# Ordering the tensor engine's gate/up matmuls against the readers of the previous chunk's PSUM banks in the feed-forward loop

A Trainium2 kernel in raw Bass, reviewed for correctness before it was run.

## The reference

~~~python
import math
import jax, jax.numpy as jnp
from jax import lax
import numpy as np
D_MODEL = 1024
BATCH = 1
SEQ = 256
DEPTH = 2
CONV_WIDTH = D_MODEL // 2
CONV_HEAD_DIM = 64
N_CONV_HEADS = CONV_WIDTH // CONV_HEAD_DIM
CONV_K = 3
SSM_WIDTH = D_MODEL - CONV_WIDTH
SSM_GROUP = 16
SSM_GROUPS = SSM_WIDTH // SSM_GROUP
SSM_STATE = 64
MIX_WIDTH = CONV_WIDTH + SSM_WIDTH
IN_COLS = 3 * CONV_WIDTH + SSM_WIDTH
D_FF = ((8 * D_MODEL // 3 + 127) // 128) * 128
PLE_DIM = 256
EPS = 1e-6
DT_MIN = 1e-3
DT_MAX = 1e-1
kernel_name = "hymba_style_conv_s5_macaron_trunk"
def rmsnorm(x, g):
    xf = x.astype(jnp.float32)
    xf = xf * lax.rsqrt(jnp.mean(xf * xf, axis=-1, keepdims=True) + EPS)
    return (xf * g.astype(jnp.float32)).astype(x.dtype)
def swiglu(u, w_gate, w_up, w_down):
    return (jax.nn.silu(u @ w_gate) * (u @ w_up)) @ w_down
def short_conv_group(z_b, z_c, z_v, conv_w, conv_b):
    v = z_c * z_v
    rhs = conv_w.astype(v.dtype)[:, None, :]
    y = lax.conv_general_dilated(
        v, rhs, window_strides=(1,), padding=[(CONV_K - 1, 0)],
        dimension_numbers=("NWC", "WIO", "NWC"), feature_group_count=CONV_WIDTH)
    return z_b * (y + conv_b.astype(v.dtype))
def s5_group(u_s, A_re, A_im, B_re, B_im, C_re, C_im, D, log_dt, glu_w, glu_b):
    f32 = jnp.float32
    bsz, L, _ = u_s.shape
    u = u_s.astype(f32).reshape(bsz, L, SSM_GROUPS, SSM_GROUP)
    ar, ai = A_re.astype(f32), A_im.astype(f32)
    dt = jnp.exp(log_dt.astype(f32))[:, None]
    mag = jnp.exp(ar * dt)
    ph = ai * dt
    lb_re, lb_im = mag * jnp.cos(ph), mag * jnp.sin(ph)
    nr, ni = lb_re - 1.0, lb_im
    den = ar * ar + ai * ai
    f_re = (nr * ar + ni * ai) / den
    f_im = (ni * ar - nr * ai) / den
    br, bi = B_re.astype(f32), B_im.astype(f32)
    bb_re = f_re[..., None] * br - f_im[..., None] * bi
    bb_im = f_re[..., None] * bi + f_im[..., None] * br
    bu_re = jnp.einsum("blgh,gph->blgp", u, bb_re)
    bu_im = jnp.einsum("blgh,gph->blgp", u, bb_im)
    a_re = jnp.broadcast_to(lb_re[None, None], (1, L, SSM_GROUPS, SSM_STATE))
    a_im = jnp.broadcast_to(lb_im[None, None], (1, L, SSM_GROUPS, SSM_STATE))
    def combine(e1, e2):
        a1r, a1i, b1r, b1i = e1
        a2r, a2i, b2r, b2i = e2
        return (a1r * a2r - a1i * a2i,
                a1r * a2i + a1i * a2r,
                a2r * b1r - a2i * b1i + b2r,
                a2r * b1i + a2i * b1r + b2i)
    _, _, h_re, h_im = lax.associative_scan(combine, (a_re, a_im, bu_re, bu_im), axis=1)
    y = (jnp.einsum("blgp,ghp->blgh", h_re, C_re.astype(f32))
         - jnp.einsum("blgp,ghp->blgh", h_im, C_im.astype(f32))
         + D.astype(f32) * u)
    y = y.reshape(bsz, L, SSM_WIDTH)
    zg = jax.nn.gelu(y)
    out = zg * jax.nn.sigmoid(zg @ glu_w.astype(f32) + glu_b.astype(f32))
    return out.astype(u_s.dtype)
def setup_inputs(seed: int = 0) -> dict:
    key = jax.random.key(seed)
    ks = iter(jax.random.split(key, 40))
    nrm = lambda shape, s: jax.random.normal(next(ks), shape, jnp.float32) * s
    gain = lambda shape: 1.0 + nrm(shape, 0.02)
    n = jnp.arange(SSM_STATE, dtype=jnp.float32)
    log_dt = jax.random.uniform(next(ks), (DEPTH, SSM_GROUPS), jnp.float32,
                                math.log(DT_MIN), math.log(DT_MAX))
    return {
        "x": nrm((BATCH, SEQ, D_MODEL), 1.0),
        "p": nrm((DEPTH, BATCH, SEQ, PLE_DIM), 1.0),
        "ffn1_norm": gain((DEPTH, D_MODEL)),
        "ffn1_w_gate": nrm((DEPTH, D_MODEL, D_FF), D_MODEL ** -0.5),
        "ffn1_w_up": nrm((DEPTH, D_MODEL, D_FF), D_MODEL ** -0.5),
        "ffn1_w_down": nrm((DEPTH, D_FF, D_MODEL), D_FF ** -0.5),
        "mix_norm": gain((DEPTH, D_MODEL)),
        "w_in": nrm((DEPTH, D_MODEL, IN_COLS), D_MODEL ** -0.5),
        "conv_w": nrm((DEPTH, CONV_K, CONV_WIDTH), CONV_K ** -0.5),
        "conv_b": nrm((DEPTH, CONV_WIDTH), 0.02),
        "ssm_A_re": -0.5 + nrm((DEPTH, SSM_GROUPS, SSM_STATE), 0.01),
        "ssm_A_im": math.pi * n + nrm((DEPTH, SSM_GROUPS, SSM_STATE), 0.01),
        "ssm_B_re": nrm((DEPTH, SSM_GROUPS, SSM_STATE, SSM_GROUP), (2 * SSM_GROUP) ** -0.5),
        "ssm_B_im": nrm((DEPTH, SSM_GROUPS, SSM_STATE, SSM_GROUP), (2 * SSM_GROUP) ** -0.5),
        "ssm_C_re": nrm((DEPTH, SSM_GROUPS, SSM_GROUP, SSM_STATE), (2 * SSM_STATE) ** -0.5),
        "ssm_C_im": nrm((DEPTH, SSM_GROUPS, SSM_GROUP, SSM_STATE), (2 * SSM_STATE) ** -0.5),
        "ssm_D": nrm((DEPTH, SSM_GROUPS, SSM_GROUP), 1.0),
        "ssm_log_dt": log_dt,
        "glu_w": nrm((DEPTH, SSM_WIDTH, SSM_WIDTH), SSM_WIDTH ** -0.5),
        "glu_b": nrm((DEPTH, SSM_WIDTH), 0.02),
        "conv_out_norm": gain((DEPTH, CONV_WIDTH)),
        "ssm_out_norm": gain((DEPTH, SSM_WIDTH)),
        "w_out": nrm((DEPTH, MIX_WIDTH, D_MODEL), MIX_WIDTH ** -0.5),
        "ffn2_norm": gain((DEPTH, D_MODEL)),
        "ffn2_w_gate": nrm((DEPTH, D_MODEL, D_FF), D_MODEL ** -0.5),
        "ffn2_w_up": nrm((DEPTH, D_MODEL, D_FF), D_MODEL ** -0.5),
        "ffn2_w_down": nrm((DEPTH, D_FF, D_MODEL), D_FF ** -0.5),
        "ple_norm": gain((DEPTH, D_MODEL)),
        "ple_w_gate": nrm((DEPTH, D_MODEL, D_MODEL), D_MODEL ** -0.5),
        "ple_w_proj": nrm((DEPTH, PLE_DIM, D_MODEL), PLE_DIM ** -0.5),
        "final_norm": gain((D_MODEL,)),
    }
def reference(x, p, ffn1_norm, ffn1_w_gate, ffn1_w_up, ffn1_w_down, mix_norm, w_in,
              conv_w, conv_b, ssm_A_re, ssm_A_im, ssm_B_re, ssm_B_im, ssm_C_re, ssm_C_im,
              ssm_D, ssm_log_dt, glu_w, glu_b, conv_out_norm, ssm_out_norm, w_out,
              ffn2_norm, ffn2_w_gate, ffn2_w_up, ffn2_w_down, ple_norm, ple_w_gate,
              ple_w_proj, final_norm):
    h = x
    for i in range(DEPTH):
        h = h + 0.5 * swiglu(rmsnorm(h, ffn1_norm[i]), ffn1_w_gate[i], ffn1_w_up[i], ffn1_w_down[i])
        z = rmsnorm(h, mix_norm[i]) @ w_in[i]
        z_b = z[..., :CONV_WIDTH]
        z_c = z[..., CONV_WIDTH:2 * CONV_WIDTH]
        z_v = z[..., 2 * CONV_WIDTH:3 * CONV_WIDTH]
        z_s = z[..., 3 * CONV_WIDTH:]
        y_a = short_conv_group(z_b, z_c, z_v, conv_w[i], conv_b[i])
        y_s = s5_group(z_s, ssm_A_re[i], ssm_A_im[i], ssm_B_re[i], ssm_B_im[i],
                       ssm_C_re[i], ssm_C_im[i], ssm_D[i], ssm_log_dt[i], glu_w[i], glu_b[i])
        y = jnp.concatenate([rmsnorm(y_a, conv_out_norm[i]), rmsnorm(y_s, ssm_out_norm[i])], axis=-1)
        h = h + y @ w_out[i]
        h = h + 0.5 * swiglu(rmsnorm(h, ffn2_norm[i]), ffn2_w_gate[i], ffn2_w_up[i], ffn2_w_down[i])
        gate = jax.nn.sigmoid(rmsnorm(h, ple_norm[i]) @ ple_w_gate[i])
        h = h + (p[i] @ ple_w_proj[i]) * gate
    return rmsnorm(h, final_norm)
_drawn_inputs = setup_inputs
def setup_inputs(seed=0):
    import zlib
    import numpy as np
    out = dict(_drawn_inputs(seed))
    spreads = {}
    factors = {'ffn1_norm': 4.585,
     'conv_b': 4.423,
     'ssm_A_re': 200.0,
     'glu_b': 8.0,
     'conv_out_norm': 19.386,
     'ssm_out_norm': 18.548,
     'ffn2_norm': 7.444,
     'ple_norm': 200.0,
     'final_norm': 21.328,
     'ssm_A_im': 29.952,
     'ssm_B_re': 40.648,
     'ssm_B_im': 41.416,
     'ssm_C_re': 40.936,
     'ssm_C_im': 41.152,
     'ssm_log_dt': 33.232}
    for name, (base, spread) in spreads.items():
        noise = np.random.default_rng([zlib.crc32(name.encode()), seed]).standard_normal(out[name].shape)
        drawn = base * np.exp(spread * noise) if base else spread * noise
        out[name] = __import__('jax').numpy.asarray(drawn.astype(out[name].dtype))
    for name, factor in factors.items():
        out[name] = (out[name] * factor).astype(out[name].dtype)
    return out
~~~

## The kernel before

This version failed with a data race:

~~~text
PsumBankConflict: PSUM bank conflict (core 0): PE WRITE(ps) and the earlier Activation READ(ps) both use PSUM bank 0, partitions 0-31, and nothing orders them: the earlier instruction is Activation instruction #29 and engine PE is only synchronized with Activation instructions through #28. Two engines may not access one 2048-byte PSUM bank within the same 32-partition quadrant at the same time, reads included and whether or not their bytes overlap (here partitions 0-127 on Activation and 0-127 on PE): the bank is one single-ported RAM per partition and the hardware does not arbitrate. On trn2 the NEFF runs to completion and NRT reports TRAINIUM_NC_ERROR_TYPE_PSUM_COLLISION (NRT_EXEC_COMPLETED_WITH_ERR, code 1004), a colliding read can return corrupted data and a colliding Activation or DVE write is mostly dropped; measured for every pairing of a PE write, an Activation read or write and a DVE read or write in one block, clean across quadrants and across banks. Order the two with a semaphore wait, or put them on different banks. (neuron-cc's scheduler fences such pairs, in a pass concourse does not run; Tile serializes the accesses to each PSUM bank.)
Prior Instruction I-621 : ACT Activation wait:S[gu_t0]>=2 out=[dt.float32@bufB_set:[[1024, 128], [1, 256]]] in=[dt.float32@ps_set:[[4096, 128], [1, 256]], 0, dt.float32@rs_set:[[2, 128], [1, 1]], 0] func=ActivationFunctionType.Silu  update:S[sil_done]++1
[cut]
~~~

Parts that the change does not touch are left out, as marked.

~~~python
import math
from contextlib import ExitStack
import concourse.bass as bass
from concourse import mybir
F32 = mybir.dt.float32
F32R = mybir.dt.float32r
I32 = mybir.dt.int32
ALU = mybir.AluOpType
ACT = mybir.ActivationFunctionType
P = 128
D = 1024
SEQ = 256
DEPTH = 2
NT = SEQ // P
KD = D // P
CW = D // 2
NCH = CW // P
FF = 2816
FC = 256
NFC = FF // FC
PLE = 256
EPS = 1e-6
UNIT = 2048
SLOTS = 3
T = 4
NCK = SEQ // T
NB = 16
GRP = 16
ST = 64
U_FFN1 = 0
U_IN = U_FFN1 + 3 * NFC
U_GLU = U_IN + 8
U_WOUT_A0 = U_GLU + 1
U_WOUT_A1 = U_WOUT_A0 + 1
U_WOUT_S = U_WOUT_A1 + 1
U_FFN2 = U_WOUT_S + 2
U_PROJ = U_FFN2 + 3 * NFC
U_GATE = U_PROJ + 1
UNITS = U_GATE + 4
assert UNITS % SLOTS == 0 and UNITS == 84
IN_COLS = [1536, 1792, 512, 1024, 768, 1280, 0, 256]
V_NORM = [0, 8, 16, 24]
V_CW, V_CB, V_GB, V_GA, V_GS = 32, 44, 48, 52, 56
V_AR, V_AI, V_LDT, V_D = 60, 76, 96, 112
LOG2E = 1.4426950408889634
LN2_HI, LN2_LO = 0.693359375, -2.12194440e-4
ROUND = 12582912.0
# ... lines 48 to 50 left out
GELU_C = math.sqrt(2 / math.pi)
UA = 8
DVE_LINKS = 6
NPV = 13
NBC = 5
NB_B = 2
ACC = (2, 3, 4, 5)
SIDE_BANKS = (0, 1, 6, 7)
GLU_BANKS = (6, 7, 0, 1)
E_BANKS = (6, 7, 2, 3)
EA = (0, 2)
STAT = (256, 0)
TURNED = (2, 3, 7)
def trunk(nc, x, p, ffn1_norm, ffn1_w_gate, ffn1_w_up, ffn1_w_down, mix_norm, w_in, conv_w, conv_b,
# ... lines 65 to 67 left out
    with ExitStack() as ctx:
        def sb(name, shape, dt=F32):
            return ctx.enter_context(nc.sbuf_tensor(name, shape, dt))
        def sem(name):
            return ctx.enter_context(nc.semaphore(name))
# ... lines 73 to 150 left out
        ps = ctx.enter_context(nc.psum_tensor("ps", [P, 8, 512], F32))
# ... lines 152 to 166 left out
        ssq_done, rs_done = sem("ssq_done"), sem("rs_done")
        gu_t0, sil_done, hid_done, down_t0 = sem("gu_t0"), sem("sil_done"), sem("hid_done"), sem("down_t0")
        ht_turned, hh_done, hl_done, acc_t0 = sem("ht_turned"), sem("hh_done"), sem("hl_done"), sem("acc_t0")
        ct_ps, ct_done, pt_ps, pth_done = sem("ct_ps"), sem("ct_done"), sem("pt_ps"), sem("pth_done")
# ... lines 171 to 192 left out
        PER_SLOT = UNITS // SLOTS
        FFN_BASE = (U_FFN1, U_FFN2)
# ... lines 195 to 206 left out
        def _(sp):
# ... lines 208 to 226 left out
            def ffn(l, base, wg, wu, wd, then=None, later=None, middle=None, after=None):
# ... lines 228 to 257 left out
                if later:
# ... lines 259 to 261 left out
                    first = 3
                with sp.Fori(first, NFC) as i:
                    chunk(i, (0, 1))
                    back(i)
                n = base + 3 * NFC - 1
                unit(l, n, n % SLOTS, rows(n % SLOTS, wd, (NFC - 1) * FC))
            def at(w, l):
                return w[bass.ds(l, 1)].rearrange("o a b -> (o a) b")
# ... lines 270 to 323 left out
        def _(act):
# ... lines 325 to 402 left out
            def silus(l, f, i, unit_b, between=None):
                for t in range(NT):
                    if t == 1 and between:
                        between()
                    if t == 0:
                        act.wait_ge(gu_t0, l * (2 * NFC) + i + (f * NFC + 1))
                    else:
                        act.wait_ge(wt_used, used(l, unit_b))
                    nc.scalar.activation(sil[:, t, :], ps[:, t, 0:FC], ACT.Silu,
                                         scale=rs[:, t:t + 1]).then_inc(sil_done, 1)
            def hidden_H(l, f, i):
                act.wait_ge(ht_turned, l * (2 * NFC) + i + (f * NFC + 1))
                src = hidden_ps() if isinstance(i, int) and i == 0 else hTf[:]
                nc.scalar.activation(hTH[:], src, ACT.Copy).then_inc(hh_done, 1)
            def last_hidden_H(l, f):
                act.wait_ge(ht_turned, l * (2 * NFC) + (f + 1) * NFC)
                for t in range(NT):
                    if t == 0:
                        act.wait_ge(down_t0, l * 2 + (f + 1))
                    else:
                        act.wait_ge(wt_used, used(l, FFN_BASE[f] + 3 * NFC - 2))
                        act.wait_ge(hl_done, l * (2 * NFC + 2) + (f + 1) * (NFC + 1) - 1)
                    nc.scalar.activation(hTH[:, :, t * P:(t + 1) * P],
                                         ps[:, 6, :].rearrange("p (k n) -> p k n", k=2)[:, :, t * P:(t + 1) * P],
# ... lines 427 to 440 left out
            def ffn(l, f):
# ... lines 442 to 465 left out
                step(1)
                with act.Fori(2, NFC) as i:
                    step(i)
                last_hidden_H(l, f)
# ... lines 470 to 627 left out
        def _(dve):
# ... lines 629 to 693 left out
            def hidden(l, f, i, between=None):
                for t in range(NT):
                    if t == 1 and between:
                        between()
                    dve.wait_ge(sil_done, l * (4 * NFC) + i * 2 + (f * 2 * NFC + t + 1))
                    nc.vector.scalar_tensor_tensor(hid[:, t, :], ps[:, t, FC:2 * FC], rs[:, t:t + 1], sil[:, t, :],
                                                   ALU.mult, ALU.mult).then_inc(hid_done, 1)
            def hidden_L(l, f, i):
                dve.wait_ge(hh_done, l * (2 * NFC + 2) + i + (f * (NFC + 1) + 1))
                src = hidden_ps() if isinstance(i, int) and i == 0 else hTf[:]
                nc.vector.tensor_tensor(hTL[:], src, hTH[:].bitcast(F32), ALU.subtract).then_inc(hl_done, 1)
            def turn_blocks(l, f, i):
                dve.wait_ge(hid_done, l * (4 * NFC) + i * 2 + (f * 2 * NFC + 2))
                for a in range(4):
                    for b in range(4):
# ... lines 709 to 711 left out
            def ffn(l, f):
# ... lines 713 to 737 left out
                step(1, params=f == 0)
                with dve.Fori(2, NFC - 1) as i:
                    step(i)
                step(NFC - 1, turned=False)
                for t in range(NT):
                    dve.wait_ge(hh_done, l * (2 * NFC + 2) + (f * (NFC + 1) + NFC + t))
                    nc.vector.tensor_tensor(hTL[:, :, t * P:(t + 1) * P],
                                            ps[:, 6, :].rearrange("p (k n) -> p k n", k=2)[:, :, t * P:(t + 1) * P],
# ... lines 746 to 1106 left out
                c0, s0 = cosT[:, :, 0], sinT[:, :, 0]
                cmul([(v(Q), whole)], [(v(R), whole)], v(CO), v(SI), v(CO), v(SI), v(TMP), v(W))
                cmul([(c0, whole)], [(s0, whole)], v(Q), v(R), v(Q), v(R), v(TMP), v(W))
                w = 1
                while w < NCK:
                    by = [a.to_broadcast([P, NB, w]) for a in tab(w - 1)]
                    o = tab(w, w)
                    src = tab(0, w)
                    cmul([(o[0], whole)], [(o[1], whole)], src[0], src[1], by[0], by[1], pa[:, :, 0:w], pb[:, :, 0:w])
                    w *= 2
                tt(v(W), v(MAG), v(MAG), ALU.mult)
                tt(v(W), v(W), v(W), ALU.mult)
                g.tensor_copy(decay[:, :, 1:NCK], v(W).unsqueeze(2).to_broadcast([P, NB, NCK - 1])).then_inc(pool_link, 1)
                links[0] += 1
                g.memset(decay[:, :, 0:1], 0.0).then_inc(pool_link, 1)
                links[0] += 1
                pool.wait_ge(b_ld, (l + 1) * (16 * NB_B))
                cmul([(bbr, whole)], [(bbi, whole)], over_h(FR), over_h(FI), br, bi, pah, pbh)
                for o, src in ((Er, bbr), (Ei, bbi)):
                    for part, sl in halves(o, T - 1):
                        link(g.tensor_copy(part, src[sl]))
                for k in range(1, T):
                    n_r, n_i = powers[k]
                    cmul(halves(Er, T - 1 - k), halves(Ei, T - 1 - k), over_h(n_r), over_h(n_i), bbr, bbi, pah, pbh)
            def setup_G0(l):
                pool.wait_ge(ct_done, l * 4 + 4)
                for n, (o, src) in enumerate(((Gr, cr), (Gi, nci))):
                    for part, sl in halves(o, 0):
                        link(g.tensor_copy(part, src[sl]))
                g.engine_nop().then_inc(ssm_ready, 1)
            def setup_G(l):
                for k in range(1, T + 1):
                    n_r, n_i = powers[k]
                    ts(v(W), v(n_i), -1.0, 0.0)
                    cmul(halves(Gr, k), halves(Gi, k), cr, nci, over_h(n_r), over_h(W), pah, pbh)
                pool.wait_ge(pt_ps, l + 1)
                g.tensor_tensor(dtmp[96:128], ident[96:128, 96:128].unsqueeze(1).to_broadcast([32, NB, 32]),
                                pvT[96:128, l, V_D:V_D + NB].unsqueeze(2).to_broadcast([32, NB, 32]),
                                ALU.mult).then_inc(ssm_ready, 1)
                pool.wait_ge(ssm_ready, l * 2 + 2)
            def mixer(l):
                for t in range(NT):
                    pool.wait_ge(ssq_done, l * 8 + (t + 3))
                    link(g.tensor_scalar(ms[:, t:t + 1], ssq[:, t:t + 1], 1.0 / D, EPS, ALU.mult, ALU.add))
                    g.tensor_tensor(rs[:, t:t + 1], ms[:, t:t + 1], mhalf[:, 0:1], ALU.pow).then_inc(rsx_done, 1)
                    pool.wait_ge(rsx_done, l * 2 + (t + 1))
                g.tensor_scalar(ms[:], ms[:], EPS, 0.0, ALU.mult, ALU.add).then_inc(ems_done, 1)
                pool.wait_ge(ems_done, l + 1)
                pool.wait_ge(kc_done, l + 1)
                g.tensor_tensor(kc[96:128], kc[96:128], dtmp[96:128], ALU.add).then_inc(kc_full, 1)
                pool.wait_ge(kc_full, l + 1)
                pool.wait_ge(et_ps, l * 8 + 8)
                for state in (Sr, Si):
                    g.memset(state[:, :, 0:1], 0.0).then_inc(s0_done, 1)
                for k in range(2):
                    pool.wait_ge(sq_done, l * 2 + (k + 1))
                    link(g.tensor_tensor(sqy[:, 0:2, :], sqy[:, 0:2, :], sqy[:, 2:4, :], ALU.add))
                    g.tensor_tensor(sqy[:, 0, :], sqy[:, 0, :], sqy[:, 1, :], ALU.add).then_inc(sqs_done, 1)
                    pool.wait_ge(msy_done, l * 2 + (k + 1))
                    g.tensor_tensor(rs_y[:, k, :], ms_y[:, k, :], mhalf[:, 0:NT], ALU.pow).then_inc(rsy_done, 1)
            clear_tables(regE)
            for t in range(NT):
                pool.wait_ge(x_ld[t], 16)
                pool.sem_inc(x_ready, (18, 2)[t])
            clear_tables(Gr, Gi)
            spread_steps(0)
            pool.wait_ge(pv_full, 1)
            for l in range(DEPTH):
                inv_rms(l, 0)
                if l == 0:
                    clear_tables(taps)
                    setup_E(l)
                setup_G0(l)
                setup_G(l)
                mixer(l)
                inv_rms(l, 2)
                if l + 1 < DEPTH:
                    pool.sem_clear(pool_link)
                    links[0] = 0
                    clear_tables(regE, Gr, Gi, taps)
                    spread_steps(l + 1)
                    setup_E(l + 1)
                inv_rms(l, 3)
            for t in range(NT):
                pool.wait_ge(ssq_done, 8 * DEPTH + (2 * t + 1))
                link(g.tensor_scalar(ms[:, t:t + 1], ssqf[:, 2 * t:2 * t + 1], 1.0, EPS, ALU.mult, ALU.add))
                pool.wait_ge(ssq_done, 8 * DEPTH + (2 * t + 2))
                link(g.tensor_tensor(ms[:, t:t + 1], ms[:, t:t + 1], ssqf[:, 2 * t + 1:2 * t + 2], ALU.add))
                g.tensor_tensor(rs[:, t:t + 1], ms[:, t:t + 1], mhalf[:, 0:1], ALU.pow).then_inc(rs_done, 1)
        @block.tensor
        def _(pe):
            mul = nc.tensor.matmul
            pe.sem_inc(wt_used, SLOTS)
            pe.wait_ge(consts, 3)
            def mm3(o, sH, sL, vH, vL, start, stop):
                mul(o, sH, vH, start=start, stop=False)
                mul(o, sH, vL, start=False, stop=False)
                return mul(o, sL, vH, start=False, stop=stop)
            def take(l, n):
                pe.wait_ge(wl_done, l * UNITS + n + (1 + SLOTS))
            def turn_x(l, m, q):
                t, h = q // 2, q % 2
                if l + m == 0:
                    pe.wait_ge(x_ld[t], 16)
                else:
                    pe.wait_ge(x_ready, l * 16 + (16 + 4 * m + q + 1))
                for k in range(4):
                    last = nc.tensor.transpose(ps[:, 2 + q, k * P:(k + 1) * P],
                                               xres[:, t, (4 * h + k) * P:(4 * h + k + 1) * P], ident[:])
                last.then_inc(xt_ps, 1)
            def gate_up_tile(slot, part, t, between=None):
                for k in range(4):
                    if k == 2 and between:
                        between()
                    at = (slice(None), 4 * part + k, slice(t * P, (t + 1) * P))
                    w = slice(512 * k, 512 * k + 512)
                    last = mm3(ps[:, t, :], uH[at], uL[at], wH[:, slot, w], wL[:, slot, w],
                               part == 0 and k == 0, part == 1 and k == 3)
                if t == 1:
                    last.then_inc(wt_used, 1)
                elif part == 1:
                    last.then_inc(gu_t0, 1)
            def gate_up(l, n, slot, part):
                take(l, n)
                for t in range(NT):
                    gate_up_tile(slot, part, t)
            def turn_vectors(l):
                pe.wait_ge(pv_full, l + 1)
                nc.tensor.transpose(ps[:, 7, 0:P], pvec[:], ident[:]).then_inc(pvt_ps, 1)
            def first_gate_up(l, f):
                base = FFN_BASE[f]
                for t in range(NT):
                    for part in range(2):
                        pe.wait_ge(ul_done, l * 16 + (8 * f + 2 * t + part + 1))
                        if t == 0:
                            pe.wait_ge(wl_half, l * UNITS + (base + part + 1))
                        gate_up_tile((base + part) % SLOTS, part, t,
                                     (lambda n=base + part: take(l, n)) if t == 0 else None)
                        if t == 0 and part == 0:
                            turn_x(l, 2 * f, 2)
                            turn_x(l, 2 * f, 3)
            def very_first_gate_up():
                for part in range(2):
                    for t in range(NT):
                        pe.wait_ge(ul_done, 2 * part + t + 1)
                        if t == 0:
                            pe.wait_ge(wl_half, part + 1)
                        def rest_of_unit():
                            take(0, part)
                            if part == 0:
                                turn_x(0, 0, 2)
                        gate_up_tile(part, part, t, rest_of_unit if t == 0 else None)
                        if part == 0 and t == 0:
                            turn_x(0, 0, 3)
                    if part == 0:
                        pe.wait_ge(pvt0_done, 1)
                        turn_vectors(0)
            def rows_tile(slot, sH, sL, k0, banks, t, first, end, beside=()):
                for k in range(2):
                    at = (slice(None), k0 + k, slice(t * P, (t + 1) * P))
                    for h in range(2):
                        w = slice(D * k + 512 * h, D * k + 512 * h + 512)
                        last = mm3(ps[:, banks[2 * t + h], :], sH[at], sL[at], wH[:, slot, w], wL[:, slot, w],
                                   first and k == 0, end and k == 1)
                        for work in beside:
                            if 4 * t + 2 * k + h in work:
                                work[4 * t + 2 * k + h]()
                return last
            def rows2(l, n, sH, sL, k0, banks, first, end, slot=None, say_t0=None, beside=(), between=None):
                slot = n % SLOTS if slot is None else slot
                take(l, n)
                last = rows_tile(slot, sH, sL, k0, banks, 0, first, end, beside)
                if say_t0:
                    last.then_inc(say_t0, 1)
                if between:
                    between()
                rows_tile(slot, sH, sL, k0, banks, 1, first, end, beside).then_inc(wt_used, 1)
            def turn_tile0(l, m):
                q0 = 4 if m == 2 else 5
                return {q0: lambda: turn_x(l, m, 0), q0 + 1: lambda: turn_x(l, m, 1)}
            def down(l, f, i, n, slot, first=False, **more):
                pe.wait_ge(hl_done, l * (2 * NFC + 2) + i + (f * (NFC + 1) + 1))
                rows2(l, n, hTH, hTL, 0, ACC, first, False, slot=slot, **more)
            def last_down(l, f):
                done = l * (2 * NFC + 2) + (f + 1) * (NFC + 1)
                pe.wait_ge(hl_done, done - 1)
                rows2(l, FFN_BASE[f] + 3 * NFC - 1, hTH, hTL, 0, ACC, False, True, say_t0=acc_t0,
                      beside=[turn_tile0(l, (1, 3)[f])], between=lambda: pe.wait_ge(hl_done, done))
            def turn_hidden(l, f, i):
                pe.wait_ge(hid_done, l * (4 * NFC) + i * 2 + (f * 2 * NFC + 2))
                for k in range(2):
                    for t in range(NT):
                        last = nc.tensor.transpose(ps[:, 6, k * SEQ + t * P:k * SEQ + (t + 1) * P],
                                                   hid[:, t, k * P:(k + 1) * P], ident[:])
                last.then_inc(ht_turned, 1)
            def step(l, f, i):
                base = FFN_BASE[f]
                for part in range(2):
                    gate_up(l, i * 3 + (base - 1 + part), (base - 1 + part) % SLOTS, part)
                down(l, f, i - 1, i * 3 + (base + 1), (base + 1) % SLOTS)
            def tap_round(l, r):
                for n, (gains, tables) in enumerate(((Gr, Er), (Gi, Ei))):
                    for j in range(4):
                        b = 4 * r + j
                        last = mul(ps[32 * j:32 * j + 32, 0, P * r:P * r + P], gains[:, b, 0, :],
                                   tables[:, b, :, :].rearrange("p s c -> p (s c)"), start=n == 0, stop=n == 1)
                if r == 3:
                    last.then_inc(kt_ps, 1)
            def turn_taps(l):
                pe.wait_ge(kt_done, l + 1)
                for r in range(4):
                    last = nc.tensor.transpose(ps[:, 1, P * r:P * r + P], kcf[:, P * r:P * r + P], ident[:])
                last.then_inc(kc_ps, 1)
            def turn_params(l, which):
                if which < 2:
                    if which == 0:
                        pe.wait_ge(pvt_done, l + 1)
                        pe.wait_ge(bc_ld, (l + 1) * (16 * NBC))
                        pe.wait_ge(tg_done, l * 16 + 4)
                    for q in range(4):
                        last = nc.tensor.transpose(ps[:, TURNED[which], q * P:(q + 1) * P],
                                                   cnat[:, which, q, :, :].rearrange("p d c -> p (d c)"), ident[:])
                    last.then_inc(ct_ps, 1)
                else:
                    for k in range(2):
                        for t in range(NT):
                            last = nc.tensor.transpose(ps[:, TURNED[which], k * SEQ + t * P:k * SEQ + (t + 1) * P],
                                                       pnat[:, t, k * P:(k + 1) * P], ident[:])
                    last.then_inc(pt_ps, 1)
            def ffn(l, f):
                base = FFN_BASE[f]
                if l + f == 0:
                    very_first_gate_up()
                else:
                    first_gate_up(l, f)
                take(l, base + 2)
                for t in range(NT):
                    pe.wait_ge(hid_done, l * (4 * NFC) + (f * 2 * NFC + t + 1))
                    gate_up_tile((base + 2) % SLOTS, 0, t)
                    if f == 1 and t == 1 and l + 1 < DEPTH:
                        turn_vectors(l + 1)
                turn_hidden(l, f, 0)
                take(l, base + 3)
                gate_up_tile((base + 3) % SLOTS, 1, 0)
                if f == 0:
                    for which in range(3):
                        turn_params(l, which)
                gate_up_tile((base + 3) % SLOTS, 1, 1)
                if f == 0:
                    pe.wait_ge(ct_done, l * 4 + 4)
                down(l, f, 0, base + 4, (base + 4) % SLOTS, first=True)
                with pe.Fori(2, NFC - 1) as i:
                    step(l, f, i)
                i = NFC - 1
                for part in range(2):
                    n = base + 3 * i - 1 + part
                    gate_up(l, n, n % SLOTS, part)
                n = base + 3 * i + 1
                down(l, f, i - 1, n, n % SLOTS, say_t0=down_t0, between=lambda: turn_hidden(l, f, i))
                last_down(l, f)
            def w_in_unit(l, j, between=None):
                n = U_IN + j
                take(l, n)
                if j in (2, 3):
                    pe.wait_ge(us_done, l * 2 + (j - 1))
                elif j in (4, 6):
                    pe.wait_ge(c_out, l * 2 + (j // 2 - 1))
                elif j in (5, 7):
                    pe.wait_ge(z_out, l * 4 + (j // 2 - 1))
                w = wH[:, n % SLOTS, :].rearrange("p (k c) -> p k c", k=KD)
                r = wL[:, n % SLOTS, :].rearrange("p (k c) -> p k c", k=KD)
                if j == 0:
                    pe.wait_ge(ul_done, l * 16 + 8)
                if j < 2:
                    pe.wait_ge((kt_done, kc_done)[j], l + 1)
                for i in range(2):
                    if i == 1 and between:
                        between()
                    for k in range(KD):
                        c = slice(i * P, (i + 1) * P)
                        last = mm3(ps[:, j % 2, i * SEQ:(i + 1) * SEQ], w[:, k, c], r[:, k, c], uH[:, k, :], uL[:, k, :],
                                   k == 0, k == KD - 1)
                last.then_inc(wt_used, 1)
            def turn_E(l, r, b):
                if r == 1 and b in EA:
                    pe.wait_ge(et_done, l * 4 + (b // 2 + 1))
                elif r == 1:
                    pe.wait_ge(etd_done, l * 4 + (b // 2 + 1))
                elif b == 2:
                    pe.wait_ge(tg_done, l * 16 + 6)
                for j in range(4):
                    last = nc.tensor.transpose(ps[:, E_BANKS[b], j * P:(j + 1) * P],
                                               (Er, Ei)[r][:, 4 * b + j, :, :].rearrange("p s c -> p (s c)"), ident[:])
                last.then_inc(et_ps, 1)
            def spread_scale(l):
                pe.wait_ge(tg_done, l * 16 + 8)
                pe.wait_ge(diag_done, l * 2 + 2)
                for t in range(NT):
                    last = mul(ps[:, 4, t * P:(t + 1) * P], ones[:], diag[:, t, :], start=True, stop=True)
                last.then_inc(rsb_ps, 1)
            def stats(l, k):
                pe.wait_ge(sqs_done, l * 2 + (k + 1))
                for t in range(NT):
                    last = mul(ps[:, 2 * k, STAT[k] + t:STAT[k] + t + 1], sqy[:, 0, t * P:(t + 1) * P], ones[:, 0:1], start=True, stop=True)
                last.then_inc(st_ps, 1)
            def mixer(l):
                def drive(h):
                    pe.wait_ge(u4a_done, l * (2 * UA) + UA * (h + 1))
                    pe.wait_ge(u4d_done, l * (2 * (16 - UA)) + (16 - UA) * (h + 1))
                    pe.wait_ge(rsb_done, l * 2 + 2)
                    pe.wait_ge(et_done, l * 4 + 4)
                    pe.wait_ge(etd_done, l * 4 + 4)
                    for b in range(8 * h, 8 * h + 8):
                        c = slice(NCK * (b % 8), NCK * (b % 8) + NCK)
                        mul(ps[:, 2 + h, c], ETr[:, b, :], u4[:, b, :], start=True, stop=True)
                        last = mul(ps[:, 4 + h, c], ETi[:, b, :], u4[:, b, :], start=True, stop=True)
                    last.then_inc(dl_ps, 1)
                def outputs(h):
                    if h == 0:
                        pe.wait_ge(taps_done, l * 10 + 10)
                    pe.wait_ge(s0_done, l * 2 + 2)
                    pe.wait_ge(s_done, l * 4 + 2 * (h + 1))
                    for q in range(4):
                        for n in range(3):
                            for e in range(2):
                                b = 4 * (2 * h + e) + q
                                states, table = ((u4[:, b, :], taps[:, b, :].rearrange("p (k c) -> p k c", k=T)),
                                                 (Sr[:, b, :], Gr[:, b, 1:T + 1, :]),
                                                 (Si[:, b, :], Gi[:, b, 1:T + 1, :]))[n]
                                last = mul(yq[64 * e:64 * e + 64, h, q], states, table,
                                           start=n == 0, stop=n == 2)
                    last.then_inc(y_ps, 1)
                def turn_y(h):
                    pe.wait_ge(zg_done, l * 2 + (h + 1))
                    for k in range(T):
                        last = nc.tensor.transpose(ps[:, 2 + h, P * k:P * k + P], t1[:, 512 * h + P * k:512 * h + P * k + P], ident[:])
                    last.then_inc(zt_ps, 1)
                pe.wait_ge(ssm_ready, l * 2 + 1)
                pe.wait_ge(ptl_done, l + 2)
                for r in range(4):
                    tap_round(l, r)
                turn_x(l, 1, 2)
                turn_x(l, 1, 3)
                for b in range(4):
                    turn_E(l, 0, b)
                turn_taps(l)
                w_in_unit(l, 0)
                spread_scale(l)
                for b in range(4):
                    turn_E(l, 1, b)
                w_in_unit(l, 1, lambda: drive(0))
                w_in_unit(l, 2)
                drive(1)
                w_in_unit(l, 3)
                outputs(0)
                w_in_unit(l, 4)
                w_in_unit(l, 5)
                outputs(1)
                w_in_unit(l, 6)
                turn_y(0)
                turn_y(1)
                w_in_unit(l, 7)
                take(l, U_GLU)
                pe.wait_ge(zg_done, l * 2 + 2)
                w = wH[:, U_GLU % SLOTS, :].rearrange("p (k c) -> p k c", k=NCH)
                r = wL[:, U_GLU % SLOTS, :].rearrange("p (k c) -> p k c", k=NCH)
                for h in range(2):
                    pe.wait_ge(zgl_done, l * 2 + (h + 1))
                    for i in range(NCH):
                        if h == 0 and i >= 2:
                            pe.wait_ge(z_out, l * 4 + (i + 1))
                        for k in range(2 * h, 2 * h + 2):
                            c = slice(i * P, (i + 1) * P)
                            high, low = (hTH[:, k, :], hTL[:, k, :]) if h == 0 else (uH[:, NCH + k, :], uL[:, NCH + k, :])
                            last = mm3(ps[:, GLU_BANKS[i], 0:SEQ], w[:, k, c], r[:, k, c], high, low, k == 0, k == NCH - 1)
                        if h == 1 and i == 1:
                            last.then_inc(glu_h0, 1)
                last.then_inc(wt_used, 1)
                pe.wait_ge(yl_done, l * 8 + 2)
                rows2(l, U_WOUT_A0, uH, uL, 0, ACC, True, False)
                pe.wait_ge(th2_done, l * 4 + 4)
                stats(l, 0)
                pe.wait_ge(yl_done, l * 8 + 4)
                rows2(l, U_WOUT_A1, uH, uL, 2, ACC, False, True, say_t0=acc_t0)
                pe.wait_ge(msy_done, l * 2 + 1)
                pe.wait_ge(yl_done, l * 8 + 6)
                rows2(l, U_WOUT_S, uH, uL, y_at(1, 0), SIDE_BANKS, True, False)
                pe.wait_ge(xa_done, l * 4 + 4)
                stats(l, 1)
                pe.wait_ge(yl_done, l * 8 + 8)
                rows2(l, U_WOUT_S + 1, uH, uL, y_at(1, 2), SIDE_BANKS, False, True, say_t0=acc_t0,
                      beside=[turn_tile0(l, 2)])
            def embedding(l):
                if l + 1 < DEPTH:
                    pe.wait_ge(pvt_done, l + 2)
                rows2(l, U_PROJ, pTH, pTL, 0, SIDE_BANKS, True, True,
                      between=lambda: (turn_x(l, 3, 2), turn_x(l, 3, 3)))
                pe.wait_ge(ul_done, l * 16 + 14)
                rows2(l, U_GATE, uH, uL, 0, ACC, True, False, between=lambda: pe.wait_ge(ul_done, l * 16 + 16))
                rows2(l, U_GATE + 1, uH, uL, 2, ACC, False, False)
                pe.wait_ge(pp_done, l * 4 + 4)
                turned = {5: lambda: (turn_x(l + 1, 0, 0), turn_x(l + 1, 0, 1))} if l + 1 < DEPTH else {}
                if l + 1 == DEPTH:
                    for j in (2, 3):
                        take(l, U_GATE + j)
                        last = rows_tile((U_GATE + j) % SLOTS, uH, uL, 2 * j, ACC, 0, False, j == 3)
                    last.then_inc(acc_t0, 1)
                    for h in range(2):
                        for j in (2, 3):
                            for k in range(2):
                                at = (slice(None), 2 * j + k, slice(P, 2 * P))
                                slot, w = (U_GATE + j) % SLOTS, slice(D * k + 512 * h, D * k + 512 * h + 512)
                                last = mm3(ps[:, ACC[2 + h], :], uH[at], uL[at], wH[:, slot, w], wL[:, slot, w],
                                           False, j == 3 and k == 1)
                        if h == 0:
                            last.then_inc(last_half, 1)
                    last.then_inc(wt_used, 2)
                    return
                for t in range(NT):
                    for j in (2, 3):
                        n = U_GATE + j
                        if t == 0:
                            take(l, n)
                        last = rows_tile(n % SLOTS, uH, uL, 2 * j, ACC, t, False, j == 3, [turned] if j == 3 else ())
                        if t == 1:
                            last.then_inc(wt_used, 1)
                        elif j == 3:
                            last.then_inc(acc_t0, 1)
            def warm(count):
                for _ in range(count):
                    mul(ps[:, 6, 0:P], ident[:], ident[:], start=True, stop=True)
            warm(5)
            pe.wait_ge(vec0_ld, 16)
            nc.tensor.transpose(ps[:, 7, 0:P], pvec0, ident[:]).then_inc(pvt0_ps, 1)
            turn_x(0, 0, 0)
            turn_x(0, 0, 1)
            warm(6)
            for l in range(DEPTH):
                ffn(l, 0)
                mixer(l)
                ffn(l, 1)
                embedding(l)
_INS = ["x", "p", "ffn1_norm", "ffn1_w_gate", "ffn1_w_up", "ffn1_w_down", "mix_norm", "w_in", "conv_w", "conv_b",
        "ssm_A_re", "ssm_A_im", "ssm_B_re", "ssm_B_im", "ssm_C_re", "ssm_C_im", "ssm_D", "ssm_log_dt", "glu_w",
        "glu_b", "conv_out_norm", "ssm_out_norm", "w_out", "ffn2_norm", "ffn2_w_gate", "ffn2_w_up", "ffn2_w_down",
        "ple_norm", "ple_w_gate", "ple_w_proj", "final_norm"]
def kernel(**inputs):
    import numpy as _np
    import concourse.bacc as _bacc
    from concourse import mybir as _mybir
# ... lines 1557 to 1559 left out
    for name in _INS:
        a = _np.ascontiguousarray(inputs[name])
        arrays[f"in_{name}_dram"] = a
        args.append(nc.dram_tensor(f"in_{name}_dram", a.shape, _mybir.dt.from_np(a.dtype), kind="ExternalInput").ap())
    args.append(nc.dram_tensor("out_0_dram", (1, SEQ, D), F32, kind="ExternalOutput").ap())
# ... lines 1565 to 1568 left out
~~~

## The change

The feed-forward loop reuses PSUM banks 0 and 1 for the gate and up products of every 256-column chunk. The middle chunks are now turned by 32x32 blocks on the vector engine, so the tensor engine's own `turn_hidden`, which waited on `hid_done`, no longer runs for them. A helper `hidden_read` restores that wait: before the gate/up matmuls of chunk i, the tensor engine waits until both tiles of chunk i-1 have been read by the Silu and by the gating multiply. It is called at the top of `step` for the looped chunks, and once more before the peeled last chunk.

~~~diff
--- before.py
+++ after.py
@@ -1298,10 +1298,13 @@
                     for t in range(NT):
                         last = nc.tensor.transpose(ps[:, 6, k * SEQ + t * P:k * SEQ + (t + 1) * P],
                                                    hid[:, t, k * P:(k + 1) * P], ident[:])
                 last.then_inc(ht_turned, 1)
+            def hidden_read(l, f, i):
+                pe.wait_ge(hid_done, l * (4 * NFC) + i * 2 + (f * 2 * NFC + 2))
             def step(l, f, i):
                 base = FFN_BASE[f]
+                hidden_read(l, f, i - 1)
                 for part in range(2):
                     gate_up(l, i * 3 + (base - 1 + part), (base - 1 + part) % SLOTS, part)
                 down(l, f, i - 1, i * 3 + (base + 1), (base + 1) % SLOTS)
             def tap_round(l, r):
@@ -1357,8 +1360,9 @@
                 down(l, f, 0, base + 4, (base + 4) % SLOTS, first=True)
                 with pe.Fori(2, NFC - 1) as i:
                     step(l, f, i)
                 i = NFC - 1
+                hidden_read(l, f, i - 1)
                 for part in range(2):
                     n = base + 3 * i - 1 + part
                     gate_up(l, n, n % SLOTS, part)
                 n = base + 3 * i + 1
~~~

## The check

The check is the build for the chip, then a run in the instruction-level simulator with its race detector on. The run must end, and the outputs must be finite and agree with the reference within bounds. The ways it can end:

A. it passes
B. a data race: two accesses to the same memory (SBUF, PSUM or DRAM) that nothing orders, a PSUM bank conflict among them
C. a semaphore race: a wait that different increments can meet, or an increment or clear that is not ordered with a wait and can change what the wait sees
D. deadlock or hang: instructions wait on each other for ever, whether the build finds the cycle, the simulator stops, or the run times out
E. NaN or inf turns up in an output or on the way
F. wrong values: finite, but they differ from the reference by more than the check allows
G. a read of memory that was never written or still holds another tile's data, or an access out of bounds
H. the build refuses the kernel: no space, an operand or instruction that the hardware rules do not allow, or a check of the builder such as low-precision accumulation
I. the chip stops the program with an error

## The review, before the run

**PSUM banks 0 and 1 (the reported conflict).** `gate_up_tile` writes `ps[:, t, :]`. ACT reads `ps[:, t, 0:FC]` in `silus`, and DVE reads `ps[:, t, FC:2 * FC]` in `hidden`. By the Trainium skill's PSUM page, any two engines on one bank and quadrant must be ordered, even when their columns are disjoint.

The new wait is on `hid_done`. DVE raises it after waiting on `sil_done`, and ACT raises `sil_done` on the Silu itself. One wait therefore covers both readers.

**Counts.** There are 2 increments per chunk and 22 per feed-forward.
- For l=0, f=0, trip i=2, `hidden_read(…, 1)` waits for 1*2+0+2 = 4, which is chunk 1 tile 1.
- For i=9 it waits for 18, and the peeled call with i-1=9 waits for 20.
- For f=1 the offset is 22, and for l=1 it is 44.
- Chunk 1 part 0 keeps its per-tile waits in `ffn`, and chunk 0 is unchanged. Every reuse is covered.

**`sil`.** Silu of chunk i overwrites what `hidden(i-1)` read. It waits on `gu_t0` for chunk i, which now comes after `hid_done` of chunk i-1. Safe.

**`hid`.** In the middle chunks, DVE both writes and turns it: `turn_blocks` waits on `hid_done` of its chunk, and `hidden_L` waits on `hh_done`, which follows `ht_turned`, before the next `hidden` if that call comes first in the elided DVE `step`. For chunk 0, PE issues `turn_hidden(l, f, 0)` before the matmul that raises `gu_t0` for chunk 1, so `hidden(1)` comes later. Safe.

**Deadlock.** `hid_done` of chunk i-1 needs `gu_t0` and `wt_used` of that chunk's gate/up units. PE issued those in the previous trip, or before the loop. `down(i-2)` is also issued before the new wait. Banks 0 and 1 force this dependency anyway, so no visible cycle is added.

**`ht_turned` has two producers.** PE raises it for chunks 0 and 10; the DVE turns must supply chunks 1 to 9. The total is 1+9+1 = 11, matching `last_hidden_H`. PE's first increment precedes `gu_t0` of chunk 1, and so precedes DVE's first. PE's last increment follows `hid_done` of chunk 10, after the DVE turns if program order follows the visible `step` calls. The waits look unambiguous.

**`hTf`.** `hidden_L(i-1)` waits on `hh_done`, so ACT's read is finished before DVE turns chunk i, provided that call comes first in the elided DVE `step`.

**Bank 6.** It is now written only for chunks 0 and 10. `down` for chunk 0 waits on `hl_done`, which orders the reads of chunk 0 before the later turn.

**`hTH`/`hTL` deserve the least trust.** `hidden_H(i-1)` overwrites `hTH`, which `down(i-2)` reads. `hidden_H` waits only on `ht_turned`. When PE turned every chunk, a turn placed after `down(i-2)` could carry this order. A turn on DVE implies only that `gate_up(i-1)` is done, and PE issues `down(i-2)` after that.

The new wait does not help, because it holds PE and not ACT. What can close the gap is the weight split. Unit base+3i+1 reuses the slot of base+3i-2, the unit of `down(i-2)`, so its split must wait for `wt_used` of that unit.

If ACT makes that split before `hidden_H(i-1)`, both buffers are covered, since `hidden_L` follows through `hh_done`. The split becomes ready no later than the old turn did, so this order is natural, but the lines are elided. The earlier message fits: PE had already synchronized with the ACT instruction just before `silu(1, 0)`, so the split of unit 5 precedes that Silu. It does not settle the order of unit 4's split against `hidden_H(0)`.

**Shapes and numerics.** The change adds waits only, and register expressions in waits already exist in these loops. The block-turn layout is not fully visible and has not yet been checked against the reference, so a small chance of wrong values remains. No new buffer or uninitialised read is added.

Chances: A 0.56, B 0.27, C 0.03, D 0.04, E 0.01, F 0.06, G 0.01, H 0.01, I 0.01.

Forecast: A

## The result

The version failed with a data race.

~~~text
RaceCondition: Single-core race (core 0)
WRITE(hTH) without proper synchronization with prior op READ(hTH) which is PE instruction #146, but this WRITE is only synchronized with PE instructions through #141.
Prior Instruction I-4075 :  PE Matmult out=[dt.float32@ps_set+1536:[[4096, 128], [1, 512]]] in=[dt.float32r@wL_set+2560:[[6144, 128], [1, 512]], dt.float32r@hTH_set:[[512, 128], [1, 128]]] start_tensor_calc=False stop_tensor_calc=False tile_size=(128, 128) tile_position=(0, 0) 
Current Instruction I-634 : ACT Activation wait:S[ht_turned]>=R[Activation_Activation_ffn_fori_628_i_snap_631] out=[dt.float32r@hTH_set:[[512, 128], [1, 512]]] in=[dt.float32@hTf_set:[[512, 128], [1, 512]], 0, 1, 0] func=ActivationFunctionType.Copy  update:S[hh_done]++1
~~~

## The repair

A later version passed the same check. Against the failing version:

~~~diff
--- before.py
+++ after.py
@@ -406,19 +406,22 @@
                         between()
                     if t == 0:
                         act.wait_ge(gu_t0, l * (2 * NFC) + i + (f * NFC + 1))
                     else:
                         act.wait_ge(wt_used, used(l, unit_b))
                     nc.scalar.activation(sil[:, t, :], ps[:, t, 0:FC], ACT.Silu,
                                          scale=rs[:, t:t + 1]).then_inc(sil_done, 1)
             def hidden_H(l, f, i):
                 act.wait_ge(ht_turned, l * (2 * NFC) + i + (f * NFC + 1))
-                src = hidden_ps() if isinstance(i, int) and i == 0 else hTf[:]
+                src = hidden_ps()
+                if not (isinstance(i, int) and i == 0):
+                    act.wait_ge(wt_used, used(l, i * 3 + (FFN_BASE[f] + 1)))
+                    src = hTf[:]
                 nc.scalar.activation(hTH[:], src, ACT.Copy).then_inc(hh_done, 1)
             def last_hidden_H(l, f):
                 act.wait_ge(ht_turned, l * (2 * NFC) + (f + 1) * NFC)
                 for t in range(NT):
                     if t == 0:
                         act.wait_ge(down_t0, l * 2 + (f + 1))
                     else:
                         act.wait_ge(wt_used, used(l, FFN_BASE[f] + 3 * NFC - 2))
                         act.wait_ge(hl_done, l * (2 * NFC + 2) + (f + 1) * (NFC + 1) - 1)
~~~

## Why

**The fault.** `hidden_H` on ACT overwrites `hTH` with a single wait of its own, `act.wait_ge(ht_turned, l * (2 * NFC) + i + (f * NFC + 1))`. For the looped chunks nothing in that wait says that PE has finished the `down` that still reads `hTH` for the chunk before.

**What the wait covers.** `turn_blocks` on DVE starts after both `hid_done` increments of its chunk. Its own increment of `ht_turned` is in omitted lines; the name and the counts imply it. `hid_done` follows `sil_done`, and Silu of tile 1 follows `wt_used` of the chunk's second gate/up unit. So for chunk c the chain reaches back to the end of `gate_up(c)`. PE issues `down(c-1)` after that, in `ffn` for chunk 0 and in `step` for the others.

**The numbers.** Counting matmuls and transposes from 1, without waits and `sem_inc`:
- `warm(5)`, one transpose, two `turn_x` and `warm(6)`: 5+1+8+6 = 20.
- `very_first_gate_up`: four tiles of 12, two `turn_x` and `turn_vectors`: 57, total 77.
- Unit 2, two tiles: 24, total 101. `turn_hidden`: 4, total 105.
- Unit 3 tile 0: 12, total 117. Three `turn_params`: 12, total 129. Unit 3 tile 1: 12, total 141.

So #141 is the matmul that raises `wt_used` for unit 3, the end of chunk 1's gate/up. `down(l, f, 0, …)` follows. Its first `mm3` is #142 to #144. In the second (t=0, k=0, h=1), `mul(o, sH, vL, …)` is #146.

The operands agree. Offset 1536 in `ps` is bank 3, which is `ACC[1]`. `wL` offset 2560 is slot 1 (2048) plus 512, and unit 4 lies in slot 4 % 3 = 1. `hTH` is read at offset 0.

The writer is a `hidden_H` inside ACT's `Fori`, and it copies from `hTf`. Since `last_hidden_H` takes chunk 10, the call in trip i should be for chunk i-1, hence chunk 1 in the first trip. The reported bound, #141, is exactly what the chain above supplies.

**The change under review.** `hidden_read` holds PE, while the missing edge must hold ACT. It neither causes nor removes this race. The ACT lines and the PE order are the same in the earlier version, so the race was probably already there behind the `PsumBankConflict` (not run separately).

**The repair.** The curing line is `act.wait_ge(wt_used, used(l, i * 3 + (FFN_BASE[f] + 1)))`. For chunk i, unit base+3i+1 is the unit of `down(i-1)`; for chunk 1 it is unit 4. PE raises `wt_used` on the last matmul of tile 1, so all reads of `hTH` and `hTL` are done. `hidden_L` is covered too, because it follows `hh_done`.

This is a real ordering edge, not a silenced check. Chunk 0 needs none: PE raises its `ht_turned` itself, in program order after earlier readers of `hTH`. Rearranging `src` only makes room for the wait. `hidden_read` stays, and with it the later version's run reported no conflict on banks 0 and 1.

**Not settled.** The evidence does not say why the tool names #146 rather than another read from #142 on. It does not show whether `hTL` would have been reported next, or which engine makes the weight splits. The failing run may have stopped before PE reached the gate/up of chunk 2, so it alone does not test `hidden_read`.

## On a chip

It can do harm on a chip: ACT could replace chunk 0's `hTH` with chunk 1's while PE still loads it, giving wrong sums in `ACC`; no page or message shown names an error that the chip would raise for this. This rests on the code and on the Trainium skill's architecture overview, which calls unsynchronised access by independent engines a real hazard. No chip run is shown, so how often the timing would hit is unknown.

## The review in hindsight

The review found the buffer and the mechanism, naming `hTH`/`hTL` as least trusted and stating that "A turn on DVE implies only that `gate_up(i-1)` is done, and PE issues `down(i-2)` after that." It then gave B 0.27 and forecast A.

The wrong step was to let the weight split close the gap: "The split becomes ready no later than the old turn did, so this order is natural". Being ready early is not an ordering edge. The argument also needed, in lines that the review itself noted were elided, that ACT makes that split, and makes it before `hidden_H`. The message refutes that condition: ACT was synchronized only through #141, before any of unit 4's matmuls.

The omitted lines could have held such an edge, so the printed code alone was not proof. It did lean the other way. `last_hidden_H` guards the same buffer explicitly, with `down_t0` for tile 0 and `act.wait_ge(wt_used, used(l, FFN_BASE[f] + 3 * NFC - 2))` for tile 1, which is the unit of the preceding `down`. `hidden_H` has no counterpart. No printed line closed the suspicion, so it was still open.

The `hid_done` counts and the reasoning on banks 0 and 1 agree with the repaired version, which keeps those waits and passes.

## What to carry to other kernels

When a producer's step moves from one engine to another, list every ordering that its semaphore carried through the old engine's program order. Here, of PE's work, an `ht_turned` raised by DVE vouched for nothing past the chunk's `gate_up`, while one raised by PE also vouches for every PE read issued before it. Check the next writer of each buffer against its last reader, and compare the loop body with the peeled last trip: a wait found in only one of them needs a reason. A wait added on the reader's engine does not by itself hold a writer on another: look for a signal, raised after the read, that the writer waits on.
